# A change to a kernel

A Trainium2 kernel in Tile. Each change is traced through the code before it is run; then its result is given, and at the end why.

## The inputs

From the reference program:

~~~python
D_MODEL = 1024
BATCH = 1
SEQ = 512
DEPTH = 2
N_MIXERS = 2
D_PLE = 256
D_FF = 2816
RMS_EPS = 1e-6
SSD_EXPAND = 2
SSD_D_INNER = SSD_EXPAND * D_MODEL
SSD_HEAD_DIM = 64
SSD_HEADS = SSD_D_INNER // SSD_HEAD_DIM
SSD_GROUPS = 8
SSD_D_STATE = 128
SSD_CONV = 5
SSD_CHUNK = 128
SSD_BC = SSD_GROUPS * SSD_D_STATE
SSD_CONV_DIM = SSD_D_INNER + 4 * SSD_BC
SSD_IN_DIM = SSD_D_INNER + SSD_CONV_DIM + 2 * SSD_HEADS
GRID_W = 64
NA_HEAD_DIM = 64
NA_HEADS = D_MODEL // NA_HEAD_DIM
NA_WIN_ROWS = 8
NA_WIN_COLS = 16
NA_QBLOCK_COLS = 16
NA_KBLOCK_COLS = NA_QBLOCK_COLS + NA_WIN_COLS
NA_RPB_ROWS = 2 * NA_WIN_ROWS - 1
NA_RPB_COLS = 2 * NA_WIN_COLS - 1
N_SSD_LAYERS = (DEPTH + 1) // 2
N_NA_LAYERS = DEPTH // 2
kernel_name = "bidir_hybrid_ssd_natten_macaron"
~~~

The reference program's inputs, by name, type and shape:

~~~text
x: float32 [1, 512, 1024]
p: float32 [2, 1, 512, 256]
ffn1_norm: float32 [2, 1024]
ffn1_w_gu: float32 [2, 1024, 5632]
ffn1_w_down: float32 [2, 2816, 1024]
mix_norm: float32 [2, 1024]
ffn2_norm: float32 [2, 1024]
ffn2_w_gu: float32 [2, 1024, 5632]
ffn2_w_down: float32 [2, 2816, 1024]
ple_norm: float32 [2, 1024]
ple_w_gate: float32 [2, 1024, 1024]
ple_w_proj: float32 [2, 256, 1024]
ple_post_norm: float32 [2, 1024]
ssd_w_in: float32 [1, 1024, 8256]
ssd_conv_w: float32 [1, 5, 6144]
ssd_conv_b: float32 [1, 6144]
ssd_dt_bias: float32 [1, 2, 32]
ssd_a_log: float32 [1, 2, 32]
ssd_d: float32 [1, 32]
ssd_norm: float32 [1, 2048]
ssd_w_out: float32 [1, 2048, 1024]
na_w_qkv: float32 [1, 1024, 3072]
na_q_norm: float32 [1, 64]
na_k_norm: float32 [1, 64]
na_rpb: float32 [1, 16, 15, 31]
na_w_out: float32 [1, 1024, 1024]
~~~

## The kernel

This version passes the check below. Parts that the changes do not touch are left out, as marked.

~~~python
from contextlib import ExitStack
import concourse.bass as bass
import concourse.tile as tile
from concourse import mybir
from concourse._compat import with_exitstack
F32 = mybir.dt.float32
F32R = mybir.dt.float32r
I32 = mybir.dt.int32
AF = mybir.ActivationFunctionType
ALU = mybir.AluOpType
AX = mybir.AxisListType
P = 128
T = 512
D = 1024
KD = D // P
DEPTH = 2
FF = 2816
NF = FF // P
FIRST = ((0, 6), (6, 10), (10, 14), (14, 18), (18, 22))
OTHERS = ((0, 4), (4, 8), (8, 12), (12, 16), (16, 22))
HT = T // 2
EPS = 1e-6
NH = 32
NG = 8
NC = T // P
NEG = -1.0e30
SCRATCH = 1024
FILL = 12288 - 10016
C_G1, C_GM, C_G2, C_GP, C_GQ = 0, 16, 32, 48, 64
C_SN = 80
C_D = 96
C_CW = 112
C_CB = 352
C_DTB, C_NQ, C_NK = 400, 401, 402
C_N = 403
M_LE, M_GE, M_GT, M_LT, M_ID, M_BLK, M_SEL = 0, 128, 256, 384, 512, 640, 768
M_N = 896
KC0 = (0, 8, 24, 32)
VAR = (0, 1, 1, 2)
# ... lines 40 to 55 left out
def trunk(ctx, tc, A, out):
    nc = tc.nc
    v, s, g, te, sy = nc.vector, nc.scalar, nc.gpsimd, nc.tensor, nc.sync
    cp = ctx.enter_context(tc.tile_pool(name="cp", bufs=1))
    sp = ctx.enter_context(tc.tile_pool(name="sp", bufs=12))
    fp = ctx.enter_context(tc.tile_pool(name="fp", bufs=1))
    v.memset(fp.tile([P, FILL // 4], F32, name="fill")[:, :1], 0.0)
    wp = ctx.enter_context(tc.tile_pool(name="wp", bufs=4))
    bp = ctx.enter_context(tc.tile_pool(name="bp", bufs=1))
    ps = ctx.enter_context(tc.tile_pool(name="ps", bufs=2, space=bass.MemoryType.PSUM))
    dp = ctx.enter_context(tc.tile_pool(name="dp", bufs=1, space=bass.MemoryType.DRAM))
    uid = [0]
    def nm(t):
        uid[0] += 1
        return f"{t}{uid[0]}"
    def sm(shape, dt=F32):
        return sp.tile([P] + list(shape), dt, name=nm("sm"), tag="sm", bufs=12)
    def slot(tag, bufs):
        return lambda dt=F32: bp.tile([P, T], dt, name=nm(tag), tag=tag, bufs=bufs)
    hs, t2, sc, sq = slot("hs", 8), slot("t2", 7), slot("sc", 15), slot("sq", 4)
    def md(dt=F32):
        return bp.tile([P, 2, T], dt, name=nm("md"), tag="md", bufs=24)
    def xa(dt=F32R):
        return md(dt)
    def rt():
        return bp.tile([P, T], F32, name=nm("rt"), tag="rt", bufs=3)
    def bank(tag, bufs):
        return ps.tile([P, T], F32, name=nm("ps"), tag=tag, bufs=bufs)
    mm_bank = lambda: bank("mm", 5)
    px_bank = lambda: bank("px", 3)
    cst = cp.tile([P, C_N], F32, name="cst")
    h = [hs() for _ in range(KD)]
    msk = cp.tile([P, M_N], F32, name="msk")
    ones_d = cp.tile([P, P], F32, name="ones_d")
    v.memset(ones_d, 1.0 / D)
    idle = ps.tile([P, T], F32, name="idle", tag="px", bufs=3)
    for _ in range(14):
        te.matmul(out=idle[:, :P], lhsT=ones_d, rhs=ones_d, start=True, stop=True)
    warm = cp.tile([P, 1], F32, name="warm")
    ident = msk[:, M_ID:M_ID + P]
    def col(i):
        return cst[:, i:i + 1]
    def park(k):
        hd = dp.tile([P, T], F32, name=nm("hd"))
        sy.dma_start(out=hd, in_=h[k])
        h[k] = None
        return hd
    def fetch(k, hd):
        h[k] = hs()
        sy.dma_start(out=h[k], in_=hd)
# ... lines 106 to 113 left out
                def ahead(p, i_):
                    if i_ == 0:
                        yield "g", [gw[p - plain // 2, x, y] for x, y in ((1, 0), (0, 0), (1, 1), (0, 1))]
                    yield "s", (p, i_)
# ... lines 118 to 153 left out
    waiting = {"wr": 0, "md": 0}
    def load_unit():
        src, tag = loads.pop(0)
        raw = wp.tile([P, 1024], F32, name=nm("wr"), tag="wr", bufs=4) if tag == "wr" else wide()
        n = src.shape[-1]
        sy.dma_start(out=raw[:, :n], in_=src)
        raws.append((raw, n, tag))
        waiting[tag] += 1
    def take():
        if not raws:
            load_unit()
        raw, n, tag = raws.pop(0)
        waiting[tag] -= 1
        return raw, n
    def top_up():
        while loads and waiting[loads[0][1]] < {"wr": 3, "md": 2}[loads[0][1]]:
            load_unit()
    def split_raw(raw, n):
        hi = wp.tile([P, 1024], F32R, name=nm("wh"), tag="wh", bufs=3)
        splits.append(s.copy(out=hi[:, :n], in_=raw[:, :n]))
        lo = wp.tile([P, 1024], F32R, name=nm("wl"), tag="wl", bufs=3)
        v.tensor_sub(out=lo[:, :n], in0=raw[:, :n], in1=hi[:, :n])
        ready.append((hi, lo))
    def wide():
        return md().rearrange("p a b -> p (a b)")
    def prep_next():
# ... lines 180 to 205 left out
        return True
    def unit(last=False):
        while (not last or not ready) and len(ready) < 3 and prep_next():
            pass
        return ready.pop(0)
    def ahead(norm):
        with tc.issue_after(norm.ss.last.ins):
            for _ in range(4):
                prep_next()
    def part(xp, x, cols):
        return xp[x][:, cols] if isinstance(xp, tuple) else xp[:, x, cols]
    def gemm(pt, w, pairs, first=True, last=True, off=0, cols=slice(0, T), behind=False):
        hi, lo = w
        n = len(pairs)
        for k, xp in enumerate(pairs):
            sl = slice((off + k) * P, (off + k + 1) * P)
            m = te.matmul(out=pt, lhsT=hi[:, sl], rhs=part(xp, 0, cols), start=first and k == 0, stop=False)
            if behind and k == 0:
                tc.keep_in_program_order(m)
            te.matmul(out=pt, lhsT=hi[:, sl], rhs=part(xp, 1, cols), start=False, stop=False)
            gemm.last = te.matmul(out=pt, lhsT=lo[:, sl], rhs=part(xp, 0, cols), start=False,
                                  stop=last and k == n - 1)
    def side_by_side(pts, pairs, mid=None, at=4):
        ws = [unit() for _ in pts]
        k = len(pairs) - 1
        for pt, w in zip(pts, ws):
# ... lines 232 to 237 left out
        for pt, w in zip(pts, ws):
            gemm(pt, w, pairs[k:], first=False, off=k)
        if mid and at > k:
            mid()
    def split(dst, src, gain):
        if gain is None:
            cast = s.copy(out=dst[:, 0, :], in_=src)
            v.tensor_sub(out=dst[:, 1, :], in0=src, in1=dst[:, 0, :])
        else:
            cast = s.activation(out=dst[:, 0, :], in_=src, func=AF.Copy, scale=gain)
            v.scalar_tensor_tensor(out=dst[:, 1, :], in0=src, scalar=gain, in1=dst[:, 0, :],
                                   op0=ALU.mult, op1=ALU.subtract)
        return cast
    def newton_rsqrt(m, y, a):
        v.tensor_scalar(out=y.bitcast(I32), in0=m.bitcast(I32), scalar1=1, scalar2=None, op0=ALU.arith_shift_right)
        v.tensor_scalar(out=y.bitcast(I32), in0=y.bitcast(I32), scalar1=-1, scalar2=0x5F3759DF,
                        op0=ALU.mult, op1=ALU.add)
        for _ in range(3):
            v.tensor_mul(out=a, in0=y, in1=y)
            v.scalar_tensor_tensor(out=a, in0=a, scalar=-0.5, in1=m, op0=ALU.mult, op1=ALU.mult)
            last = v.scalar_tensor_tensor(out=y, in0=a, scalar=1.5, in1=y, op0=ALU.add, op1=ALU.mult)
        return last
    class SumSq:
        def __init__(self):
            self.acc = None
        def add(self, src, fast=False):
            q = sq()
            s.activation(out=q, in_=src, func=AF.Square)
            if self.acc is None:
                self.acc = q
            else:
                (v if fast else g).tensor_add(out=self.acc, in0=self.acc, in1=q)
        def rsqrt(self, scale=1.0, eps=EPS):
            pt = px_bank()
            te.matmul(out=pt, lhsT=ones_d, rhs=self.acc, start=True, stop=True)
            m, a, y = sc(), sc(), rt()
            v.tensor_scalar(out=m, in0=pt, scalar1=scale, scalar2=eps, op0=ALU.mult, op1=ALU.add)
            newton_rsqrt(m, y, a)
            return y
        def begin(self, scale=1.0, eps=EPS):
            pt = px_bank()
            for c in range(NC):
                te.matmul(out=pt[:, c:c + 1], lhsT=self.acc[:, c * P:(c + 1) * P], rhs=ones_d[:, :1],
                          start=True, stop=True)
            m, a, self.y = sm([NC]), sm([NC]), sm([NC])
            v.tensor_scalar(out=m, in0=pt[:, :NC], scalar1=scale, scalar2=eps, op0=ALU.mult, op1=ALU.add)
            self.last = newton_rsqrt(m, self.y, a)
        def end(self):
            pt = px_bank()
            for c in range(NC):
                te.matmul(out=pt[:, c * P:(c + 1) * P], lhsT=self.y[:, c:c + 1].to_broadcast([P, P]), rhs=ident,
                          start=True, stop=True)
            r = rt()
            s.copy(out=r, in_=pt)
            return r
    class Norm:
        def __init__(self, gain, alloc=xa):
            self.gain = gain
            self.alloc = alloc
            self.ss = SumSq()
            self.pairs = []
        def prep(self, k, count=True):
            pr = self.alloc()
            self.last_cast = split(pr, h[k], col(self.gain + k))
            self.pairs.append(pr)
            if count:
                self.count(k)
        def count(self, k, fast=False):
            self.ss.add(h[k], fast=fast or k == KD - 1)
        def factor(self):
            return self.ss.rsqrt()
        def begin(self, half=False):
            if half:
                self.ss.begin(4.0, 4.0 * EPS)
            else:
                self.ss.begin()
        def end(self):
            return self.ss.end()
    def ffn(norm, nxt, between=None, first=None, at=4):
        R = [None]
        mids = {}
        held = []
        def mid():
            norm.begin()
            ahead(norm)
# ... lines 323 to 354 left out
        def activate(f, pg, pu):
            gm = t2()
            v.tensor_mul(out=gm, in0=pg, in1=R[0])
            s.activation(out=gm, in_=gm, func=AF.Silu)
            um = t2()
            v.tensor_mul(out=um, in0=pu, in1=R[0])
            v.tensor_mul(out=um, in0=um, in1=gm)
            m = md(F32R)
            split(m, um, None)
            mids[f] = m
        xs = [[None] * 4 for _ in range(7)]
        x11 = []
        def sc_r():
            return bp.tile([P, T], F32R, name=nm("sc"), tag="sc", bufs=15)
# ... lines 369 to 389 left out
            def room():
                if kk < 3:
                    return sc_r(), sc_r()
                m = md(F32R)
                return m[:, 0, :], m[:, 1, :]
# ... lines 395 to 418 left out
            def add(to, other):
                v.tensor_add(out=k[to], in0=pt, in1=k[other])
# ... lines 421 to 449 left out
        def halve(hl, x, c):
            x = x.rearrange("p (j t) -> p j t", j=2)
            s.copy(out=hl[0][:, :, c], in_=x)
            v.tensor_sub(out=hl[1][:, :, c], in0=x, in1=hl[0][:, :, c])
        made, left = None, [0, 1, 2, 3]
        chunks = FIRST if first else OTHERS
        for what, *a in ffn_order(chunks):
# ... lines 457 to 466 left out
            else:
                c, d = a
                last = c == len(chunks) - 1
                pt = mm_bank() if last else px_bank()
                gemm(pt, unit(last and d == KD - 1), [mids[f] for f in range(*chunks[c])])
                v.scalar_tensor_tensor(out=h[d], in0=pt, scalar=0.5, in1=h[d], op0=ALU.mult, op1=ALU.add)
                if last:
                    nxt(d)
                    if d in (2, 4) and made is not None:
                        made[d // 2]()
        return made and made[0]
    def ple_proj(l):
# ... lines 479 to 488 left out
        ss = SumSq()
        pp = []
        w = None
        for n in range(KD):
            if n % 4 == 0:
                w = unit()
            pt = mm_bank()
            gemm(pt, w, prs, off=2 * (n % 4))
            if n % 2 == 0:
                cur = xa(F32)
            dst = cur[:, n % 2, :]
            s.copy(out=dst, in_=pt)
            ss.add(dst)
            pp.append(dst)
        def finish():
            r3 = ss.end()
            for n in range(KD):
                pp[n] = (pp[n], r3)
        yield pp, (lambda: ss.begin(4.0, 4.0 * EPS)), finish
    def ple(l, norm, pp, nxt):
        halves = (slice(0, T // 2), slice(T // 2, T))
        def gate(n, pt, R, cs):
            if isinstance(pp[n], tuple):
                p_, r3 = pp[n]
                tc.keep_in_program_order(
                    v.scalar_tensor_tensor(out=p_, in0=p_, scalar=col(C_GQ + 8 * l + n), in1=r3, op0=ALU.mult,
                                           op1=ALU.mult))
                pp[n] = p_
            u = t2()[:, cs]
            v.tensor_mul(out=u, in0=pt, in1=R[:, cs])
            s.activation(out=u, in_=u, func=AF.Tanh)
            v.scalar_tensor_tensor(out=u, in0=u, scalar=1.0, in1=pp[n][:, cs], op0=ALU.add, op1=ALU.mult)
            v.tensor_add(out=h[n][:, cs], in0=h[n][:, cs], in1=u)
        R = None
        for n in range(KD):
            if n == KD - 1 and nxt is done:
                w = unit()
                for x, cs in enumerate(halves):
                    pt = mm_bank()
                    gemm(pt[:, cs], w, norm.pairs, cols=cs)
                    gate(n, pt[:, cs], R, cs)
                    (sy, s)[x].dma_start(out=out[:, n, cs], in_=h[n][:, cs])
                continue
            pt = mm_bank()
            gemm(pt, unit(n == KD - 1), norm.pairs, behind=n == 0)
            if n == 0:
                norm.begin(half=True)
                held = pt
                continue
            if n == 1:
                R = norm.end()
# ... lines 540 to 544 left out
    def ssd(norm, nxt):
        ccw = cp.tile([P, 288], F32, name="ccw")
        v.tensor_scalar(out=ccw, in0=cst[:, C_CW:C_CW + 288], scalar1=0.5, scalar2=None, op0=ALU.mult)
        ea = cp.tile([P, 64], F32, name="ea")
        sy.dma_start(out=ea, in_=A["alog"].to_broadcast([P, 64]))
        tc.keep_in_program_order(s.activation(out=ea, in_=ea, func=AF.Exp))
        ones_t = cp.tile([P, P], F32, name="ones_t")
        v.memset(ones_t, 1.0)
        hk = list(h)
        hd = [park(k) for k in range(KD)]
        ptd = mm_bank()
        gemm(ptd, unit(), norm.pairs)
        norm.begin()
        pt0, w0 = mm_bank(), unit()
        gemm(pt0, w0, norm.pairs[:5], last=False)
        R = norm.end()
        gemm(pt0, w0, norm.pairs[5:], first=False, off=5)
        keep = md()
        dtk = keep[:, 0, :].rearrange("p (c k) -> p c k", c=NC)
        cum = keep[:, 1, :256].rearrange("p (d c h) -> p d c h", d=2, c=NC)
        dte = keep[:, 1, 256:].rearrange("p (d c h) -> p d c h", d=2, c=NC)
        cdec = cp.tile([P, 3, 2, 32], F32, name="cdec")
        crow = dp.tile([2, NH, T], F32, name="crow")
        vrow = dp.tile([2, NH, T], F32, name="vrow")
# ... lines 569 to 577 left out
        def steps():
            c4 = lambda ap: ap.rearrange("p (c k) -> p c k", c=NC)
            pt = px_bank()
            for c in range(NC):
                te.transpose(out=pt[:, c * 64:(c + 1) * 64], in_=zf[:64, c * P:(c + 1) * P], identity=ident[:64, :64])
            z, e, q, acc = [sc()[:, :256] for _ in range(4)]
            s.copy(out=z, in_=pt[:, :256])
            v.scalar_tensor_tensor(out=e, in0=z, scalar=-1.0, in1=z, op0=ALU.mult, op1=ALU.max)
            s.activation(out=e, in_=e, func=AF.Exp, scale=-1.0)
            v.tensor_scalar(out=q, in0=e, scalar1=2.0, scalar2=None, op0=ALU.add)
            v.reciprocal(out=q, in_=q)
            g.tensor_mul(out=e, in0=e, in1=q)
            g.tensor_mul(out=q, in0=e, in1=e)
            v.tensor_scalar(out=acc, in0=q, scalar1=1.0 / 15, scalar2=None, op0=ALU.mult)
            for i in (13, 11, 9, 7, 5, 3):
                v.scalar_tensor_tensor(out=acc, in0=acc, scalar=1.0 / i, in1=q, op0=ALU.add, op1=ALU.mult)
            v.scalar_tensor_tensor(out=acc, in0=acc, scalar=1.0, in1=e, op0=ALU.add, op1=ALU.mult)
            v.tensor_scalar(out=z, in0=z, scalar1=0.0, scalar2=None, op0=ALU.max)
            v.scalar_tensor_tensor(out=dtk[:, :, :64], in0=c4(acc), scalar=2.0, in1=c4(z), op0=ALU.mult, op1=ALU.add)
            v.scalar_tensor_tensor(out=dtk[:, :, 64:], in0=dtk[:, :, :64], scalar=-1.0,
                                   in1=ea.unsqueeze(1).to_broadcast([P, NC, 64]), op0=ALU.mult, op1=ALU.mult)
            pc = px_bank()
            for i, (mk, o) in enumerate(((M_LE, 64), (M_GE, 96), (M_GT, 64), (M_LT, 96))):
                te.matmul(out=pc[:, i * P:(i + 1) * P], lhsT=msk[:, mk:mk + P], rhs=dtk[:, :, o:o + 32],
                          start=True, stop=True)
            s.copy(out=keep[:, 1, :256], in_=pc[:, :256])
            s.activation(out=keep[:, 1, 256:], in_=pc[:, 256:], func=AF.Exp)
            pz = px_bank()
            te.matmul(out=pz[:, :256], lhsT=ones_t, rhs=dtk[:, :, 64:128], start=True, stop=True)
            for st in range(3):
                for dr in range(2):
                    c = st if dr == 0 else 3 - st
                    s.activation(out=cdec[:, st, dr, :], in_=pz[:, c * 64 + dr * 32:c * 64 + dr * 32 + 32], func=AF.Exp)
            v.tensor_mul(out=dte, in0=dte, in1=dtk[:, :, :64].rearrange("p c (d h) -> p d c h", d=2))
            v.tensor_scalar(out=dtk[:, :, 64:], in0=dtk[:, :, :64], scalar1=1.0e-37, scalar2=None, op0=ALU.max)
            s.activation(out=dtk[:, :, 64:], in_=dtk[:, :, 64:], func=AF.Ln)
            pr = px_bank()
            rowt = sc()
            for dr in range(2):
                te.transpose(out=pr[:, dr * P:(dr + 1) * P], in_=keep[:, 1, dr * P:(dr + 1) * P], identity=ident)
            s.copy(out=rowt[:, :256], in_=pr[:, :256])
            s.activation(out=rowt[:, 256:], in_=pr[:, :256], func=AF.Exp)
            for dr in range(2):
                for c in range(NC):
                    sy.dma_start(out=crow[dr, :, c * P:(c + 1) * P], in_=rowt[c * 32:(c + 1) * 32, dr * P:(dr + 1) * P])
                    sy.dma_start(out=vrow[dr, :, c * P:(c + 1) * P],
                                 in_=rowt[c * 32:(c + 1) * 32, 256 + dr * P:256 + (dr + 1) * P])
        ydram = dp.tile([16, P, T], F32, name="ydram")
        ss = SumSq()
        def conv(src, ct, dst, raw):
            if raw:
                xb = t2()
                v.tensor_mul(out=xb, in0=src, in1=R)
                src = xb
            a = t2()
            w = lambda j: ccw[:, j * 48 + ct:j * 48 + ct + 1]
            s.activation(out=a, in_=src, func=AF.Identity, scale=w(2), bias=ccw[:, 240 + ct:241 + ct])
            for j in (0, 1, 3, 4):
                o = j - 2
                lo, hi = max(0, -o), T - max(0, o)
                v.scalar_tensor_tensor(out=a[:, lo:hi], in0=src[:, lo + o:hi + o], scalar=w(j), in1=a[:, lo:hi],
                                       op0=ALU.mult, op1=ALU.add)
            th = t2()
            s.activation(out=th, in_=a, func=AF.Tanh)
            v.scalar_tensor_tensor(out=dst, in0=th, scalar=1.0, in1=a, op0=ALU.add, op1=ALU.mult)
        def project(gi):
            bt, ct_, xt, zt = md(), md(), md(), md()
            cts = (16 + gi, 32 + gi, 24 + gi, 40 + gi, 2 * gi, 2 * gi + 1)
            dsts = (bt[:, 0], bt[:, 1], ct_[:, 0], ct_[:, 1], xt[:, 0], xt[:, 1])
            for i in range(8):
                raw = gi == 0 and i < 3
                if gi == 0 and i == 0:
                    pt = pt0
                else:
                    pt = mm_bank()
                    gemm(pt, unit(), norm.pairs if raw else xn)
                if gi > 1 and i == 0:
                    yield
                if i < 6:
                    conv(pt, cts[i], dsts[i], raw)
                else:
                    th = t2()
                    s.activation(out=th, in_=pt, func=AF.Tanh, scale=0.5)
                    v.scalar_tensor_tensor(out=zt[:, i - 6, :], in0=th, scalar=1.0, in1=pt, op0=ALU.add, op1=ALU.mult)
                yield bt, ct_, xt, zt
        def bc4(ap):
            return ap.unsqueeze(2).to_broadcast([P, 4, 64])
        def f4(ap):
            return ap.rearrange("p (a b) -> p a b", a=4)
        cs = lambda c: slice(c * P, (c + 1) * P)
        def expo(gi, j):
            hd, dr = 4 * gi + j // 2, j % 2
            cb = hs()
            sy.dma_start(out=cb, in_=crow[dr, hd:hd + 1, :].to_broadcast([P, T]))
            e = sc()
            for c in range(NC):
                s.activation(out=e[:, cs(c)], in_=cb[:, cs(c)], func=AF.Relu, scale=-1.0,
                             bias=cum[:, dr, c, hd:hd + 1])
            for c in range(NC):
                s.activation(out=e[:, cs(c)], in_=e[:, cs(c)], func=AF.Exp, scale=-1.0,
                             bias=dtk[:, c, 64 + dr * 32 + hd:65 + dr * 32 + hd])
            return e
        def scan(gi, bt, ct_, xt, zt, e0):
            h0 = 4 * gi
            es = [e0]
            def masked(j):
                g.tensor_mul(out=es[j], in0=es[j], in1=cbm[j % 2])
                if j % 2:
                    g.tensor_add(out=es[j - 1], in0=es[j - 1], in1=es[j])
            tok = []
            for c in range(NC):
                pt = px_bank() if c < 3 else mm_bank()
                for i, src in enumerate((xt[:, 0], xt[:, 1], bt[:, 0], bt[:, 1])):
                    te.transpose(out=pt[:, cs(i)], in_=src[:, cs(c)], identity=ident)
                if c % 2 == 0:
                    tk = md()
                copied[:] = [s.copy(out=tk[:, c % 2, :], in_=pt)]
                tok.append(tk[:, c % 2, :])
            if gi == NG - 1:
                yield
            cbm = []
            for dr in range(2):
                pt = px_bank()
                for c in range(NC):
                    te.matmul(out=pt[:, cs(c)], lhsT=bt[:, dr, cs(c)], rhs=ct_[:, dr, cs(c)], start=True, stop=True)
                m = sc()
                mk = (M_LE, M_GE)[dr]
                v.tensor_mul(out=m.rearrange("p (c q) -> p c q", c=NC), in0=pt.rearrange("p (c q) -> p c q", c=NC),
                             in1=msk[:, mk:mk + P].unsqueeze(1).to_broadcast([P, NC, P]))
                cbm.append(m)
            es.append(expo(gi, 1))
            yield
            xds = []
            for st in range(3):
                xd = sc()
                for dr in range(2):
                    c = st if dr == 0 else 3 - st
                    dl = slice(dr * 256, (dr + 1) * 256)
                    g.tensor_mul(out=f4(xd[:, dl]), in0=f4(tok[c][:, :256]), in1=bc4(dte[:, dr, c, h0:h0 + 4]))
                xds.append(xd)
            masked(0)
            masked(1)
            es.append(expo(gi, 2))
            masked(2)
            yield
            final = gi == NG - 1
            es.append(expo(gi, 3))
            masked(3)
            if final:
                es.append(expo(gi, 4))
                masked(4)
            yield
            prev = []
            for st in range(3):
                if st % 2 == 0:
                    pv = md()
                dst = pv[:, st % 2, :]
                xd = xds[st]
                pt = px_bank()
                for dr in range(2):
                    c = st if dr == 0 else 3 - st
                    dl = slice(dr * 256, (dr + 1) * 256)
                    te.matmul(out=pt[:, dl], lhsT=tok[c][:, 256 + dr * P:256 + (dr + 1) * P], rhs=xd[:, dl],
                              start=True, stop=True)
                if st == 0:
                    s.copy(out=dst, in_=pt)
                else:
                    for dr in range(2):
                        dl = slice(dr * 256, (dr + 1) * 256)
                        v.tensor_mul(out=f4(dst[:, dl]), in0=f4(prev[-1][:, dl]), in1=bc4(cdec[:, st, dr, h0:h0 + 4]))
                    v.tensor_add(out=dst, in0=dst, in1=pt)
                prev.append(dst)
            for j in (5, 6) if final else (4,):
                es.append(expo(gi, j))
                masked(j)
            yield
            def within(j):
                pd = px_bank()
                for c in range(NC):
                    for hh in range(2):
                        o = (2 * j + hh) * 64
                        te.matmul(out=pd[hh * 64:(hh + 1) * 64, cs(c)], lhsT=tok[c][:, o:o + 64],
                                  rhs=es[4 * j + 2 * hh][:, cs(c)], start=c == 0, stop=c == NC - 1)
                y = sc()
                v.scalar_tensor_tensor(out=y, in0=xt[:, j, :], scalar=col(C_D + 2 * gi + j), in1=pd,
                                       op0=ALU.mult, op1=ALU.add)
                return y
            def across(j):
                res = []
                for dr in range(2):
                    po = px_bank()
                    vb = hs()
                    for hh in range(2):
                        hd = h0 + 2 * j + hh
                        sy.dma_start(out=vb[hh * 64:(hh + 1) * 64, :],
                                     in_=vrow[dr, hd:hd + 1, :].to_broadcast([64, T]))
                    cc = (1, 2, 3) if dr == 0 else (0, 1, 2)
                    for c in cc:
                        st = c - 1 if dr == 0 else 2 - c
                        o = dr * 256 + j * P
                        te.matmul(out=po[:, cs(c)], lhsT=prev[st][:, o:o + P], rhs=ct_[:, dr, cs(c)],
                                  start=True, stop=True)
                    rg = slice(cc[0] * P, (cc[-1] + 1) * P)
                    v.tensor_mul(out=vb[:, rg], in0=po[:, rg], in1=vb[:, rg])
                    res.append((rg, vb))
                return res
            def gated(j, y, parts):
                for rg, vb in parts:
                    g.tensor_add(out=y[:, rg], in0=y[:, rg], in1=vb[:, rg])
                def finish():
                    v.tensor_mul(out=y, in0=y, in1=zt[:, j, :])
                    ss.add(y)
                    if gi == NG - 1:
                        late.append(y)
                    else:
                        sy.dma_start(out=ydram[2 * gi + j], in_=y)
                if gi == NG - 1:
                    finish()
                else:
                    pending.append(finish)
            y = within(0)
            for j in (7,) if final else (5,):
                es.append(expo(gi, j))
                masked(j)
            yield
            gated(0, y, across(0))
            if final:
                parts = across(1)
                yield
                gated(1, within(1), parts)
                yield
                return
            es.append(expo(gi, 6))
            masked(6)
            yield
            es.append(expo(gi, 7))
            masked(7)
            parts = across(1)
            yield
            gated(1, within(1), parts)
            yield
        late, pending = [], []
        rows = {}
        def row(k, pr):
            if k in rows:
                return rows.pop(k)
            yt = pr[:, 1, :].bitcast(F32)
            sy.dma_start(out=yt, in_=ydram[k])
            return yt
        def early_rows():
            for k in range(6):
                rows[k] = t2()
                sy.dma_start(out=rows[k], in_=ydram[k])
            for k in (6, 7):
                held_[k] = md(F32R)
                rows[k] = row(k, held_[k])
        held_, row_cast = {}, []
        copied = []
        def pairs_of(ks):
            res = []
            for k in ks:
                pr = held_.pop(k) if k in held_ else md(F32R)
                yt = row(k, pr) if k < 14 else late[k - 14]
                row_cast[:] = [split(pr, yt, col(C_SN + k))]
                res.append(pr)
            return res
        parts = []
        def out_half():
            two = [(mm_bank(), unit()) for _ in range(2)]
            for d in range(KD):
                if d < 2:
                    for k in range(4 * d, 4 * d + 4):
                        for pt, w in two:
                            gemm(pt, w, prs[k:k + 1], first=k == 0, last=k == 7, off=k)
                    done_ = [pt for pt, _ in two] if d else []
                else:
                    done_ = [mm_bank()]
                    gemm(done_[0], unit(), prs)
                for pt in done_:
                    if len(parts) % 2 == 0:
                        m = md()
                    s.copy(out=m[:, len(parts) % 2, :], in_=pt)
                    parts.append(m[:, len(parts) % 2, :])
                yield
        for i, cur in enumerate(project(0)):
            if i == 2:
                steps()
        e0 = expo(0, 0)
        for gi in range(NG):
            beside = project(gi + 1) if gi + 1 < NG else out_half()
            sn = scan(gi, *cur, e0)
            if gi == NG - 1:
                next(sn)
                prs = pairs_of(range(8))
            if gi:
                if gi < NG - 1:
                    next(beside)
                next(sn)
            for i, r in enumerate(beside):
                cur = r
                while pending:
                    with tc.issue_after((row_cast if gi == NG - 1 else copied)[0].ins):
                        pending.pop(0)()
                if i or gi == NG - 1:
                    next(sn, None)
                if i == 5 and gi == NG - 2:
                    early_rows()
                if i == 6 and gi + 1 < NG:
                    e0 = expo(gi + 1, 0)
            if not gi:
                next(sn)
        prs = pairs_of(range(8, 16))
        ss.begin(0.5, 4.0 * EPS)
        for d in range(KD):
            pt, w = mm_bank(), unit(d == KD - 1)
            gemm(pt, w, prs[:4], last=False)
            if d == 0:
                r2 = ss.end()
            old = sc()
            sy.dma_start(out=old, in_=hd[d])
            gemm(pt, w, prs[4:], first=False, off=4)
            h[d] = hs()
            u = t2()
            grid = "p (r c) -> p r c"
            by_column = h[d].rearrange("p (c r) -> p r c", c=64)
            if d < KD - 1:
                v.tensor_add(out=u, in0=pt, in1=parts[d])
                v.tensor_mul(out=u, in0=u, in1=r2)
                v.tensor_add(out=by_column, in0=old.rearrange(grid, c=64), in1=u.rearrange(grid, c=64))
            else:
                v.tensor_mul(out=u, in0=parts[d], in1=r2)
                v.tensor_add(out=by_column, in0=old.rearrange(grid, c=64), in1=u.rearrange(grid, c=64))
                w = t2()
                v.tensor_mul(out=w.rearrange("p (c r) -> p r c", c=64), in0=pt.rearrange(grid, c=64),
                             in1=r2.rearrange(grid, c=64))
                v.tensor_add(out=h[d], in0=h[d], in1=w)
            nxt(d)
    def attention(norm, nxt):
        hd = [park(k) for k in range(KD)]
        gqk = cp.tile([P, 1], F32, name="gqk")
        v.scalar_tensor_tensor(out=gqk, in0=col(C_NQ), scalar=0.125, in1=col(C_NK), op0=ALU.mult, op1=ALU.mult)
        kz = []
        R = None
        sel_ = sc(F32R)
        sel = sel_[:, :P]
        s.copy(out=sel, in_=msk[:, M_SEL:M_SEL + P])
        def keys(js):
            nonlocal R
            raw, sq_, wait = [], [], []
            for j in js:
                if j == 7:
                    yield
                if j == 0:
                    pts = [mm_bank(), mm_bank()]
                    side_by_side(pts, norm.pairs, norm.begin, 7)
                    wait += enumerate(pts)
                if j < 2:
                    continue
                pt = mm_bank()
                if j == 2:
                    w = unit()
                    gemm(pt, w, norm.pairs[:4], last=False)
                    R = norm.end()
                    gemm(pt, w, norm.pairs[4:], first=False, off=4)
                else:
                    gemm(pt, unit(), norm.pairs)
                if j == 4:
                    yield
                wait.append((j, pt))
                while wait:
# ... lines 948 to 953 left out
                    s.activation(out=q, in_=kj, func=AF.Square)
                    s.copy(out=qh, in_=q)
                    g.tensor_sub(out=ql, in0=q, in1=qh)
                    sq_ += [(i, qh), (i, ql)]
                    raw.append(kj)
            yield
            kst = px_bank()
            with tc.issue_after(gemm.last.ins):
                for n, (j, q) in enumerate(sq_):
                    o = 16 * j + 2 * js[0]
                    te.matmul(out=kst[:8], lhsT=sel[:, o:o + 8], rhs=q, start=n == 0, stop=n == 7)
                m, rk, ra = sc(), sc(), sc()
                v.tensor_scalar(out=m[:8], in0=kst[:8], scalar1=EPS, scalar2=None, op0=ALU.add)
            yield
            newton_rsqrt(m[:8], rk[:8], ra[:8])
            rkd = dp.tile([8, T], F32, name=nm("rkd"))
            sy.dma_start(out=rkd, in_=rk[:8])
            yield
            for i in range(4):
                rb = sc()
                for a in range(2):
                    r_ = slice(a * 64, (a + 1) * 64)
                    sy.dma_start(out=rb[r_], in_=rkd[2 * i + a:2 * i + a + 1, :].to_broadcast([64, T]))
                v.scalar_tensor_tensor(out=rb, in0=raw[i], scalar=gqk, in1=rb, op0=ALU.mult, op1=ALU.mult)
                kn = md(F32R)
                split(kn, rb, None)
                kd = dp.tile([P, 2, T], F32, name=nm("kd"))
                sy.dma_start(out=kd, in_=kn.bitcast(F32))
                kz.append(kd)
                if js[0]:
                    yield
            yield
        made = {}
        def half_gemm(pt, w, half):
            gemm(pt, w, norm.pairs[4 * half:4 * half + 4], first=half == 0, last=half == 1, off=4 * half)
        def project(j):
            bt, bu = md().rearrange("p x (y k) -> p (x y) k", y=2), sq().rearrange("p (x k) -> p x k", x=2)
            sy.dma_start(out=bt, in_=A["bias"][j, :, :4, :])
            sy.dma_start(out=bu, in_=A["bias"][j, :, 4:, :])
            bias = [[(bt[:, n] if n < 4 else bu[:, n - 4]) for n in range(3 * a, 3 * a + 3)] for a in range(2)]
            pt, w = mm_bank(), unit()
            half_gemm(pt, w, 0)
            yield
            half_gemm(pt, w, 1)
            qb = t2()
            v.tensor_mul(out=qb, in0=pt, in1=R)
            qq = sc()
            s.activation(out=qq, in_=qb, func=AF.Square)
            qs = [bp.tile([P, T], F32R, name=nm("hs"), tag="hs", bufs=8) for _ in range(2)]
            s.copy(out=qs[0], in_=qb)
            v.tensor_sub(out=qs[1], in0=qb, in1=qs[0])
            qk = []
            for a in range(2):
                r_ = slice(a * 64, (a + 1) * 64)
                qt = bp.tile([P, T], F32R, name=nm("hs"), tag="hs", bufs=8)
                kt = md(F32R)
                for x in range(2):
                    c_ = slice(x * 64, (x + 1) * 64)
                    sy.dma_start(out=qt[c_].bitcast(F32), in_=qs[x][r_].bitcast(F32))
                    sy.dma_start(out=kt[c_].bitcast(F32), in_=kz[j][r_])
                qk.append((qt, kt))
            yield
            pt, w = mm_bank(), unit()
            half_gemm(pt, w, 0)
            pq = px_bank()
            for b in range(4):
                te.matmul(out=pq[:, 2 * b:2 * b + 2], lhsT=qq[:, b * P:(b + 1) * P], rhs=msk[:, M_BLK:M_BLK + P:64],
                          start=True, stop=True)
            mq, rq = sm([8]), sm([8])
            v.tensor_scalar(out=mq, in0=pq[:, :8], scalar1=EPS, scalar2=None, op0=ALU.add)
            newton_rsqrt(mq, rq, sm([8]))
            yield
            half_gemm(pt, w, 1)
            vt = t2()
            v.tensor_mul(out=vt, in0=pt, in1=R)
            made[j] = (bias, qk, rq, vt)
            yield
        opr = [None] * 8
        def attend(j):
            bias, qk, rq, vt = made.pop(j)
            st, pT = {}, {}
            def scores(bs):
                pscore = [px_bank() for _ in range(2)]
                for n, b in enumerate(bs):
                    for (qt, kt), p in zip(qk, pscore):
                        for y in range(2):
                            te.matmul(out=p[:, n * 256:(n + 1) * 256], lhsT=qt[:, b * P:(b + 1) * P],
                                      rhs=kt[:, y, KC0[b] * 8:KC0[b] * 8 + 256], start=y == 0 and n == 0,
                                      stop=y == 1 and n == 1)
                for n, b in enumerate(bs):
                    soften(b, [p[:, n * 256:(n + 1) * 256] for p in pscore])
            def soften(b, pscore):
                x = st[b] = sc()
                for a in range(2):
                    sl = slice(a * 256, (a + 1) * 256)
                    v.scalar_tensor_tensor(out=x[:, sl], in0=pscore[a], scalar=rq[:, 2 * b + a:2 * b + a + 1],
                                           in1=bias[a][VAR[b]], op0=ALU.mult, op1=ALU.add)
                mx, su = sm([2]), sm([2])
                v.tensor_reduce(out=mx, in_=x.rearrange("p (a k) -> p a k", a=2), axis=AX.X, op=ALU.max)
                v.tensor_scalar(out=mx, in0=mx, scalar1=-1.0, scalar2=None, op0=ALU.mult)
                for a in range(2):
                    sl = slice(a * 256, (a + 1) * 256)
                    s.activation(out=x[:, sl], in_=x[:, sl], func=AF.Exp, bias=mx[:, a:a + 1],
                                 accum_out=su[:, a:a + 1])
                v.reciprocal(out=su, in_=su)
                for a in range(2):
                    sl = slice(a * 256, (a + 1) * 256)
                    if a:
                        v.tensor_scalar(out=x[:, sl], in0=x[:, sl], scalar1=su[:, a:a + 1], scalar2=None, op0=ALU.mult)
                    else:
                        s.activation(out=x[:, sl], in_=x[:, sl], func=AF.Copy, scale=su[:, a:a + 1])
            vk_ = md()
            def values(half):
                pv = px_bank()
                for i in range(4):
                    b, u = 2 * half + i // 2, i % 2
                    k0 = KC0[b] * 8 + u * P
                    te.transpose(out=pv[:, i * P:(i + 1) * P], in_=vt[:, k0:k0 + P], identity=ident)
                s.copy(out=vk_[:, half, :], in_=pv)
            vk = vk_.rearrange("p x (i d) -> p (x i) d", d=P)
            def turn(b):
                pp = px_bank()
                x = st.pop(b)
                for i in range(4):
                    te.transpose(out=pp[:, i * P:(i + 1) * P], in_=x[:, i * P:(i + 1) * P], identity=ident)
                y = pT[b] = sc()
                s.copy(out=y, in_=pp)
            def weigh(po):
                for b in range(3, -1, -1):
                    y = pT.pop(b)
                    for u in range(2):
                        for a in range(2):
                            i = 2 * a + u
                            te.matmul(out=po[a * 64:(a + 1) * 64, b * P:(b + 1) * P],
                                      lhsT=vk[:, 2 * b + u, a * 64:(a + 1) * 64], rhs=y[:, i * P:(i + 1) * P],
                                      start=b == 3 and u == 0, stop=b == 0 and u == 1)
            for x in range(2):
                scores((2 * x, 2 * x + 1))
                values(x)
                yield
            for x in range(2):
                turn(2 * x)
                turn(2 * x + 1)
                yield
            po = mm_bank()
            weigh(po)
            op = opr[j] = md(F32R)
            split(op, po, None)
            yield
        outs = []
        def out_start():
            for d in range(4):
                pt, w = mm_bank(), unit()
                gemm(pt, w, opr[:3], last=False)
                yield
                gemm(pt, w, opr[3:6], first=False, last=False, off=3)
                outs.append((pt, w))
                yield
        near, far = keys(range(4)), keys(range(4, 8))
        next(near)
        next(far)
        next(near)
        next(near)
        next(far)
        next(near)
        next(far)
        live = []
        for j in range(9):
            beside = project(j) if j < 8 else out_start()
            for n, _ in enumerate(beside):
                if (j, n) == (0, 1) or n == 1 and 0 < j < 6:
                    next(far)
                for x in list(live):
                    if next(x, 0) == 0:
                        live.remove(x)
            if j < 8:
                live.append(attend(j))
        for x in live:
            list(x)
        for d in range(KD):
            if d < 4:
                pt, w = outs[d]
                gemm(pt, w, opr[6:], first=False, off=6)
            else:
                pt = mm_bank()
                gemm(pt, unit(d == KD - 1), opr)
            fetch(d, hd[d])
            v.tensor_add(out=h[d], in0=pt, in1=h[d])
# ... lines 1142 to 1145 left out
    begun = [(loads.pop(0)[0], wp.tile([P, 1024], F32, name=nm("wr"), tag="wr", bufs=4)) +
# ... lines 1147 to 1149 left out
    for _ in begun:
        next(todo)
    def half(x):
        return slice(512 * x, 512 * x + 512)
    def bring(u, x):
        sy.dma_start(out=begun[u][1][:, half(x)], in_=begun[u][0][:, half(x)])
    def cut(u, x):
        src, raw, hi, lo = begun[u]
        cast = s.copy(out=hi[:, half(x)], in_=raw[:, half(x)])
        v.tensor_sub(out=lo[:, half(x)], in0=raw[:, half(x)], in1=hi[:, half(x)])
        return cast
    order = (0, (0, 0), (1, 0), 1, (2, 0), (3, 0), 2, 3, (0, 1), (1, 1), 4, 5, (2, 1), (3, 1), 6, 7)
# ... lines 1162 to 1169 left out
    for o in order:
        if isinstance(o, int):
            n.prep(o, False)
        else:
            last_cut = cut(*o)
    def first(pts, pairs):
        done_ = [0] * 4
        here, cut_ = 0, [0] * 4
        for o in order:
            if isinstance(o, int):
                here = o + 1
            else:
                cut_[o[0]] += 1
            for u in range(4):
                while done_[u] < min(here, 4 * cut_[u]):
                    k = done_[u]
                    gemm(pts[u], begun[u][2:], pairs[k:k + 1], first=k == 0, last=k == KD - 1, off=k)
                    done_[u] += 1
        prep_next()
        with tc.issue_after(splits[-1].ins):
            for k in range(KD):
                n.count(k, True)
        while len(ready) < 3:
            prep_next()
    for i in range(stop):
        l, w = divmod(i, 4)
        last = i == stop - 1
        m = None if last else Norm(gains[i + 1], (lambda: md(F32R)) if w == 2 else xa)
        nxt = done if last else m.prep
        if w == 0:
            ffn(n, nxt, first=first if i == 0 else None, at=8)
        elif w == 1:
            (ssd if l % 2 == 0 else attention)(n, nxt)
        elif w == 2:
            pp = ffn(n, nxt, ple_proj(l))
        else:
            ple(l, n, pp, nxt)
        n = m
def prepare(inp):
    import numpy as np
    def units(w):
        k, n = w.shape[0] // P, w.shape[1] // P
        return w.reshape(k, P, n, P).transpose(2, 1, 0, 3).reshape(n, P, k * P)
# ... lines 1213 to 1232 left out
    order = [64]
    for gi in range(NG):
        order += [32 + gi, 48 + gi, 40 + gi, 56 + gi, 16 + 2 * gi, 17 + 2 * gi, 2 * gi, 2 * gi + 1]
    o["w_in"] = wi[order]
# ... lines 1237 to 1283 left out
def kernel(**inputs):
# ... lines 1285 to 1287 left out
    arrays = {f"in_{k}_dram": a for k, a in prepare(inputs).items()}
    nc = bacc.Bacc("TRN2", target_bir_lowering=False, num_devices=1, dynamic_dma_scratch_size=SCRATCH)
    A = {k[3:-5]: nc.dram_tensor(k, a.shape, mybir.dt.from_np(a.dtype), kind="ExternalInput").ap()
         for k, a in arrays.items()}
    out = nc.dram_tensor("out_0_dram", (P, KD, T), F32, kind="ExternalOutput").ap()
# ... lines 1293 to 1298 left out
~~~

## The check

Each version is built for the chip and then run in the instruction-level simulator with its race detector on. The run must end, and the outputs must be finite and agree with the reference within bounds. A version can fail by a data race, a semaphore race, a deadlock, NaN or inf, wrong values, a read of memory that it has not written, or a refusal by the build. The simulator fills memory that was never written with NaN and refuses most reads of bytes that still belong to an earlier tile. Tile gives a tile its slot at its first write; tiles of one tag take their slots in the order in which the code first writes them, while other ready work may be reordered; a deadlock over slots is found when the kernel is built.

## Change 1, to the kernel above

~~~diff
--- before.py
+++ after.py
@@ -686,12 +686,14 @@
                     g.tensor_add(out=es[j - 1], in0=es[j - 1], in1=es[j])
             tok = []
             for c in range(NC):
-                pt = px_bank() if c < 3 else mm_bank()
-                for i, src in enumerate((xt[:, 0], xt[:, 1], bt[:, 0], bt[:, 1])):
+                pt = px_bank() if c % 2 == 0 else mm_bank()
+                srcs = [xt[:, 0], xt[:, 1]] + [bt[:, dr] for dr in range(2) if c != 3 - 3 * dr]
+                w_ = P * len(srcs)
+                for i, src in enumerate(srcs):
                     te.transpose(out=pt[:, cs(i)], in_=src[:, cs(c)], identity=ident)
                 if c % 2 == 0:
                     tk = md()
-                copied[:] = [s.copy(out=tk[:, c % 2, :], in_=pt)]
+                copied[:] = [s.copy(out=tk[:, c % 2, :w_], in_=pt[:, :w_])]
                 tok.append(tk[:, c % 2, :])
             if gi == NG - 1:
                 yield
@@ -737,7 +739,7 @@
                 for dr in range(2):
                     c = st if dr == 0 else 3 - st
                     dl = slice(dr * 256, (dr + 1) * 256)
-                    te.matmul(out=pt[:, dl], lhsT=tok[c][:, 256 + dr * P:256 + (dr + 1) * P], rhs=xd[:, dl],
+                    te.matmul(out=pt[:, dl], lhsT=tok[c][:, 256 + P * (st and dr):384 + P * (st and dr)], rhs=xd[:, dl],
                               start=True, stop=True)
                 if st == 0:
                     s.copy(out=dst, in_=pt)
@@ -795,18 +797,21 @@
                     finish()
                 else:
                     pending.append(finish)
-            y = within(0)
-            for j in (7,) if final else (5,):
-                es.append(expo(gi, j))
-                masked(j)
-            yield
-            gated(0, y, across(0))
             if final:
+                y = within(0)
+                es.append(expo(gi, 7))
+                masked(7)
+                yield
+                gated(0, y, across(0))
                 parts = across(1)
                 yield
                 gated(1, within(1), parts)
                 yield
                 return
+            es.append(expo(gi, 5))
+            masked(5)
+            yield
+            here = across(0)
             es.append(expo(gi, 6))
             masked(6)
             yield
@@ -814,7 +819,9 @@
             masked(7)
             parts = across(1)
             yield
-            gated(1, within(1), parts)
+            ys = [within(j) for j in range(2)]
+            gated(0, ys[0], here)
+            gated(1, ys[1], parts)
             yield
         late, pending = [], []
         rows = {}
@@ -863,29 +870,31 @@
             if i == 2:
                 steps()
         e0 = expo(0, 0)
+        before = None
         for gi in range(NG):
             beside = project(gi + 1) if gi + 1 < NG else out_half()
             sn = scan(gi, *cur, e0)
             if gi == NG - 1:
+                next(before)
                 next(sn)
                 prs = pairs_of(range(8))
             if gi:
                 if gi < NG - 1:
                     next(beside)
+                    next(before)
                 next(sn)
             for i, r in enumerate(beside):
                 cur = r
                 while pending:
                     with tc.issue_after((row_cast if gi == NG - 1 else copied)[0].ins):
                         pending.pop(0)()
-                if i or gi == NG - 1:
+                if gi == NG - 1 or i and (i < 7 or not gi):
                     next(sn, None)
                 if i == 5 and gi == NG - 2:
                     early_rows()
                 if i == 6 and gi + 1 < NG:
                     e0 = expo(gi + 1, 0)
-            if not gi:
-                next(sn)
+            before = sn
         prs = pairs_of(range(8, 16))
         ss.begin(0.5, 4.0 * EPS)
         for d in range(KD):
@@ -1072,7 +1081,7 @@
                 s.copy(out=vk_[:, half, :], in_=pv)
             vk = vk_.rearrange("p x (i d) -> p (x i) d", d=P)
             def turn(b):
-                pp = px_bank()
+                pp = (px_bank, mm_bank)[b % 2]()
                 x = st.pop(b)
                 for i in range(4):
                     te.transpose(out=pp[:, i * P:(i + 1) * P], in_=x[:, i * P:(i + 1) * P], identity=ident)
@@ -1089,12 +1098,15 @@
                                       start=b == 3 and u == 0, stop=b == 0 and u == 1)
             for x in range(2):
                 scores((2 * x, 2 * x + 1))
-                values(x)
                 yield
+            values(0)
+            yield
+            values(1)
             for x in range(2):
                 turn(2 * x)
                 turn(2 * x + 1)
                 yield
+            yield
             po = mm_bank()
             weigh(po)
             op = opr[j] = md(F32R)
~~~

### Trace

1. The hunks, in diff order.
   - `tok`: odd c uses `mm`, even c uses `px`. One `bt` transpose is dropped at c=0 and at c=3, and the copy width becomes `w_`.
   - `prev` matmul: new `lhsT` columns.
   - Tail of `scan`: non-final groups defer both `within` calls and hold the `across(0)` results (`hs`, `sc`, `px`).
   - Driver: the last segment of a scan runs as `before` in the next group.
   - `turn`: odd b uses `mm`.
   - `attend`: `values` moves, and there are more yields before `weigh(po)`, which touches `mm`, `sc`, `md`.

2. Do the `tok` columns match their readers? The condition `c != 3 - 3 * dr` drops dr=1 at c=0 and dr=0 at c=3. So c=0 holds xt0, xt1, bt0 and c=3 holds xt0, xt1, bt1, each 384 wide. c=1 and c=2 hold all four. Reads:
   - st=0: dr=0 takes c=0 at 256 (bt0), and dr=1 takes c=3 at 256 (bt1).
   - st=1: dr=0 takes c=1 at 256, and dr=1 takes c=2 at 384.
   - st=2: dr=0 takes c=2 at 256, and dr=1 takes c=1 at 256+128*(2 and 1)=384.

   All are right. Columns 384:512 of c=0 and c=3 are never read: `within` reads up to 256 and `xds` reads `[:, :256]`. The copy reads only the written PSUM columns `:w_`. Closed.

3. Does each scan get its eight segments? A non-final scan yields after: cbm/e1, xds/e2, e3, prev/e4, e5, across(0)/e6, e7/across(1), and ys. That is 8.
   - gi=0: i=1..7 gives 7 calls, and the eighth is `next(before)` at gi=1.
   - gi=3: one call before the loop and i=1..6 give 7, and the eighth comes at gi=4.
   - gi=7: `next(before)` finishes scan 6. The final scan takes two calls and then eight, with the default `None`.

   `before` is None only at gi=0, where nothing calls it.

4. Is `ydram` written before its reads? Group g pushes two `finish` closures, popped at i=0 of g+1. `early_rows` at gi=6 reads rows 0..7, which are groups 0..3. Rows 12 and 13 are written in the first trip of gi=7, before `pairs_of(range(8, 16))`. Closed.

5. Slots in the SSD part.
   - `hs` (8): `here` holds 2, `parts` holds 2, and each `cb` is transient. It fits.
   - `sc` (15): after e7 the live tiles are e0, e2, e4, e6, then the next e0, y0, y1, making 7. In the next group y0 and y1 wait for `copied`, with cbm 2, e1 and xds 3 beside them. It stays under 15.
   - `mm` (5): one open project bank plus two `tok` banks.
   - `md`: `tok` and `xt` were already held to the old eighth segment by `within(1)`. The `xn` lines are left out, but this change adds no longer-lived tile at the old peak.

   In `finish`, `issue_after` holds the square behind the current `tok` copy, which does not need y. No cycle here.

6. The `attend` segments. New order: 1 scores(0,1); 2 scores(2,3); 3 values(0); 4 values(1), turn 0, turn 1; 5 turn 2, turn 3; 6 empty; 7 `po = mm_bank()`, `weigh(po)`, split. Before, `weigh` was segment 5. `project(j)` gives four trips. So attend(0) runs segments 1-4 beside project(1) and 5-7 beside project(2) at n=0,1,2.

   Is `opr` filled when Python reads it? `out_start` reads `opr[3:6]` at j=8, n=1. attend(5) ends at j=7, n=2. Closed.

7. `sc` in attention: at j=2, n=1 there are pT(0) 4, x(1) 4 and qq 1, with the far keys beside them. Lines 948 to 953 hide the tag of `kj`. If it were `sc`, raw holds three after its first release, making 12 live. That fits. `vk_` of j is last read at j+2, n=2, ahead of the next `values(0)` in `live` order.

8. The end of attention, j=8. `out_start` runs first in each trip: d=0 opens at n=0, d=1 at n=2, d=2 at n=4, d=3 at n=6. Each keeps `(pt, w)` in `outs` until `gemm(pt, w, opr[6:], first=False, off=6)`. `mm` count: four held banks plus po(7) is five, so the number alone fits. Does the order of first writes fit too?
   - attend(7) is appended after j=7, so its segment k runs at n=k-1. `weigh` falls at n=6.
   - At n=6 `beside` is advanced before `live`, so the code writes pt(d=3) before po(7).
   - Before the change, `weigh` was segment 5, at n=4: after pt(d=2) and before pt(d=3).

9. Can pt(d=3) be written without po(7)? Its gemm reads the fourth `w`. `split_raw` makes `hi` with `tag="wh", bufs=3` and `lo` with `tag="wl", bufs=3`. The pairs of d=0, 1, 2 occupy all three slots, since each is read again with `off=6`. hi(d=3) therefore waits for release of hi(d=0), after its last read.
   - That last read multiplies with `opr[6:]`, which includes `opr[7]`.
   - `opr[7]` is the split of po(7).
   - po(7) is an `mm` tile, first written after pt(d=3), because tiles of one tag take their first writes in code order.
   - pt(d=3) waits for hi(d=3).

   The cycle is: hi(d=3) → hi(d=0) release → opr[7] → po(7) → pt(d=3) → hi(d=3). A spare `mm` bank does not help, since the order is fixed within the tag.

10. Could the three slots be escaped? `prep_next` and the load plan are partly left out, but the printed `unit` returns what `split_raw` appends to `ready`, and no other printed producer in this phase exists. The passing version also held four weights against three slots. It escaped because po(7) came before pt(d=3), so attend(7) could finish while hi(d=3) waited. That explains why the old order worked.

11. Moving `turn(1)` and `turn(3)` to `mm` for attend(7) puts them at n=3 and n=4, with two and three output banks held. Both come before pt(d=3), so they join no cycle.

12. Weighing: the SSD hunks close on column indices, segment counts and slots. The `attend` hunk delays po(7) past pt(d=3) and ties `wh` and `mm` into a cycle that holds on every schedule and is found at build. The forecast is a slot deadlock. The remaining doubt is whether a left-out line of `prep_next` gives the weights another home.

Verdict before the run: it deadlocks (chance of passing: 10 in 100).

### Result

The version deadlocked.

~~~text
DeadlockException: Deadlock detected!
Tile wh3287_18550 (needed by I-18551, InstTensorCopy from kernel.py::173) is waiting for a slot of tag 'wh' of pool 'wp' (bufs=3); all of that tag's slots are held by wh3212_18209, wh3245_18343, wh3262_18442.
Tile wr3301_18625 (needed by I-18626, InstDMACopy from kernel.py::159) is waiting for a slot of tag 'wr' of pool 'wp' (bufs=4); all of that tag's slots are held by wr3214_18213, wr3247_18347, wr3264_18446, wr3289_18554.
If the tiles on a line above must be live at the same time, raise bufs= for their tag or give some of them another tag.
  line 1305, in kernel: with tile.TileContext(nc) as tc:
~~~

## Trying a fix

Step 9 found this. `wh3287_18550` is hi(d=3); `wh3212_18209`, `wh3245_18343` and `wh3262_18442` are hi of d=0, 1, 2. The `wr` line follows, its four raws likely queued behind that split. One repair is to write po(7) before pt(d=3); dropping attend(7)'s empty segment does.

~~~diff
--- before.py
+++ after.py
@@ -1107,5 +1107,6 @@
                 turn(2 * x + 1)
                 yield
-            yield
+            if j < 7:
+                yield
             po = mm_bank()
             weigh(po)
~~~

With `j` at 7, `weigh` becomes segment 6 and runs at n=5, after pt(d=2) and before pt(d=3) at n=6. Then `opr[7]` needs no fourth weight, and the slots of `wh` can turn over. Three output banks plus po(7) make four of five `mm`; pt(d=3) makes five. All other heads keep the change's spacing. The remaining risk is a value or race fault that the build's refusal hid, which seems small. Chance of passing: 88 in 100.

The patched version passed the check.

The run confirms that dropping the empty segment for `attend(7)` cures the cycle and that no second fault lay behind it; the patched version was not run on a chip. It adds no ordering edge. It gives up only that segment of the last head, while `attend(0)` to `attend(6)` keep it. That the four raws queue behind the split stays a guess at left-out lines. No other place needs the same mend.

## Why change 1 failed

The deciding rule is that tiles of one tag take their first writes in the order of the code; the check states it. A free bank therefore cannot go to a later `mm` tile while an earlier one waits for a weight. Before the change, `weigh` as segment 5 fell at n=4, ahead of the d=3 bank at n=6, and that order protected `out_start`.

On a chip. The build stops while the instructions are being ordered, so no program exists and nothing reaches a chip.

The trace in hindsight. The forecast was right and so was its cause. Steps 8 and 9 decided it, and both hold. The message names no `mm` shortage, which agrees with step 9 that a spare bank does not help. Step 7 rested on an assumed tag for `kj` in left-out lines, and the `xn` part of step 5 on left-out lines too. Step 5 is also too wide where it puts `finish` behind the `tok` copy: the closures of group 6, popped at gi=7, are placed behind `row_cast` instead. That cast belongs to row 7 and does not need their y either, so no cycle follows. The result settles step 12's doubt: the left-out part of `prep_next` gives the weights no other home. The patched version keeps the SSD hunks and passes with them.

To carry over. When a change adds, drops or moves a yield or a first write in interleaved generators, recount at which trip each tile of a shared tag is first written. Then check whether a tile now placed later in that tag must finish before the slots needed by an earlier one are freed.
